# A change to a kernel

A Trainium2 kernel in Tile for eight cores. Each change is traced through the code before it is run; then its result is given, and at the end why.

## The inputs

From the reference program:

~~~python
D_MODEL = 1024
BATCH = 1
SEQ = 512
DEPTH = 2
GRID_W = 64
CTX_LEN = 256
ROPE_THETA = 10000.0
EPS = 1e-6
Q_BLOCK = 128
MLA_HEADS = 4
MLA_Q_RANK = 256
MLA_KV_RANK = 128
MLA_NOPE = 64
MLA_ROPE = 32
MLA_V = 64
DIFF_HEADS = 4
DIFF_QK = 32
DIFF_V = 2 * DIFF_QK
GQA_HEADS = 8
GQA_KV_HEADS = 2
GQA_DIM = 64
GQA_GROUP = GQA_HEADS // GQA_KV_HEADS
MIX_WIDTH = MLA_HEADS * MLA_V + DIFF_HEADS * DIFF_V + GQA_HEADS * GQA_DIM
FFN_HIDDEN = -(-8 * D_MODEL // (3 * 256)) * 256
IN_SIZES = (
    MLA_Q_RANK,
    MLA_KV_RANK + MLA_ROPE,
    DIFF_HEADS * 2 * DIFF_QK,
    DIFF_HEADS * 2 * DIFF_QK,
    DIFF_HEADS * DIFF_V,
    GQA_HEADS * GQA_DIM,
    GQA_KV_HEADS * GQA_DIM,
    GQA_KV_HEADS * GQA_DIM,
)
IN_WIDTH = sum(IN_SIZES)
MLA_SCALE = 1.0 / math.sqrt(MLA_NOPE + MLA_ROPE)
DIFF_SCALE = 1.0 / math.sqrt(DIFF_QK)
GQA_SCALE = 1.0 / math.sqrt(GQA_DIM)
kernel_name = "hymba_style_mla_diff_gqa_dit_block"
_drawn_inputs = setup_float32
def setup_float32(seed: int = 0) -> dict:
    key = jax.random.key(0)
    ks = iter(jax.random.split(key, 32))
    def nrm(shape, scale):
        return jax.random.normal(next(ks), shape, jnp.float32) * scale
    def gain(shape):
        return 1.0 + 0.05 * jax.random.normal(next(ks), shape, jnp.float32)
    D = D_MODEL
    return {
        "x": nrm((BATCH, SEQ, D), 1.0),
        "c": nrm((BATCH, D), 1.0),
        "ctx": nrm((BATCH, CTX_LEN, D), 1.0),
        "c_ctx": nrm((D,), 1.0),
        "w_ada": nrm((DEPTH, D, 6 * D), 0.5 * D ** -0.5),
        "b_ada": nrm((DEPTH, 6 * D), 0.01),
        "g_attn_pre": gain((DEPTH, D)),
        "g_attn_post": gain((DEPTH, D)),
        "w_in": nrm((DEPTH, D, IN_WIDTH), D ** -0.5),
        "g_mla_q": gain((DEPTH, MLA_Q_RANK)),
        "w_mla_qb": nrm((DEPTH, MLA_Q_RANK, MLA_HEADS * (MLA_NOPE + MLA_ROPE)), MLA_Q_RANK ** -0.5),
        "g_mla_kv": gain((DEPTH, MLA_KV_RANK)),
        "w_mla_kvb": nrm((DEPTH, MLA_KV_RANK, MLA_HEADS * (MLA_NOPE + MLA_V)), MLA_KV_RANK ** -0.5),
        "lambda_q1": nrm((DEPTH, DIFF_QK), 0.1),
        "lambda_k1": nrm((DEPTH, DIFF_QK), 0.1),
        "lambda_q2": nrm((DEPTH, DIFF_QK), 0.1),
        "lambda_k2": nrm((DEPTH, DIFF_QK), 0.1),
        "g_diff_sub": gain((DEPTH, DIFF_V)),
        "g_gqa_q": gain((DEPTH, GQA_DIM)),
        "g_gqa_k": gain((DEPTH, GQA_DIM)),
        "w_out": nrm((DEPTH, MIX_WIDTH, D), MIX_WIDTH ** -0.5),
        "g_ffn_pre": gain((DEPTH, D)),
        "g_ffn_post": gain((DEPTH, D)),
        "w_ffn_gate": nrm((DEPTH, D, FFN_HIDDEN), D ** -0.5),
        "w_ffn_up": nrm((DEPTH, D, FFN_HIDDEN), D ** -0.5),
        "w_ffn_down": nrm((DEPTH, FFN_HIDDEN, D), FFN_HIDDEN ** -0.5),
    }
def setup_float32(seed=0):
    import zlib
    import numpy as np
    out = dict(_drawn_inputs(seed))
    spreads = {}
    factors = {'g_attn_pre': 3.248,
     'g_attn_post': 2.794,
     'g_mla_q': 8.0,
     'g_mla_kv': 7.177,
     'lambda_q1': 7.352,
     'lambda_k1': 8.0,
     'lambda_q2': 7.781,
     'lambda_k2': 6.442,
     'g_diff_sub': 3.172,
     'g_gqa_q': 8.0,
     'g_gqa_k': 8.0,
     'g_ffn_post': 2.901}
    for name, (base, spread) in spreads.items():
        noise = np.random.default_rng([zlib.crc32(name.encode()), seed]).standard_normal(out[name].shape)
        drawn = base * np.exp(spread * noise) if base else spread * noise
        out[name] = __import__('jax').numpy.asarray(drawn.astype(out[name].dtype))
    for name, factor in factors.items():
        out[name] = (out[name] * factor).astype(out[name].dtype)
    return out
def setup_inputs():
    return {k: jnp.asarray(v).astype(jnp.bfloat16) for k, v in setup_float32(0).items()}
~~~

## The kernel

This version passes the check below. Parts that the changes do not touch are left out, as marked.

~~~python
import math
import numpy as np
import concourse.bass as bass
from concourse import mybir
BF = mybir.dt.bfloat16
H16 = mybir.dt.float16
F32 = mybir.dt.float32
ACT = mybir.ActivationFunctionType
ALU = mybir.AluOpType
AX = mybir.AxisListType
RG = [list(range(8))]
D = 1024
T = 96
NL = 64
EPS = 1e-6
MLA_SCALE = 1.0 / math.sqrt(96)
# ... lines 17 to 47 left out
def kernel(tc, ins, outs):
    nc = tc.nc
    V, S, G, PE = nc.vector, nc.scalar, nc.gpsimd, nc.tensor
# ... lines 51 to 55 left out
    with ExitStack() as es:
        P1 = es.enter_context(tc.sbuf_pool(name="persist", bufs=1))
        PW = es.enter_context(tc.sbuf_pool(name="weights", bufs=1))
        WK = es.enter_context(tc.sbuf_pool(name="work", bufs=1))
        PS = es.enter_context(tc.psum_pool(name="ps", bufs=2))
        def big(dt=F32):
            n = 512 if dt == F32 else 1024
            return PS.tile([128, 2, n], dt, name="big", tag="big", bufs=2)
        def st(dt=F32):
            return PS.tile([128, 512 if dt == F32 else 1024], dt, name="st", tag="st", bufs=4)
        def touch(dst, src):
            G.tensor_copy(dst, src)
        def exchange(pairs, n_sems=None, **kw):
            with tc.collective(
                replica_groups=RG, shared_outs=[o for o, _, _ in pairs], sems=len(pairs)
            ) as cc:
                incs = []
                for (o, i, pat), sem in zip(pairs, cc.sems):
                    incs.append(cc.remote_dma_broadcast_einops(o, i, remote_sem=sem, **pat))
                for (o, i, pat), sem, inc in zip(pairs, cc.sems, incs):
                    cc.wait_inc(sem, inc, acquire=[o])
        AG = dict(repeat="R p f -> S p R f")
        AGV = dict(repeat="R b t f -> S (R t) b f")
        A2A = dict(rearrange="R p S f -> S p R f")
        c2 = P1.tile([128, 2], BF, name="c2")
        nc.scalar.dma_start(out=c2[:, 0:1], in_=ins["c"][0].unsqueeze(1))
        nc.scalar.dma_start(out=c2[:, 1:2], in_=ins["c_ctx"].unsqueeze(1))
        vga = P1.tile([16, 128], BF, name="vga")
        nc.scalar.dma_start(out=vga[:], in_=ins["g_attn_pre"].rearrange("l (b p) -> (l b) p", p=128))
        tc.keep_in_program_order(S.preload_act_table_set("silu_and_others"))
# ... lines 86 to 96 left out
        identh = P1.tile([128, 128], H16, name="identh")
        nc.sync.dma_start(out=identh[:], in_=eye[:, :])
# ... lines 99 to 115 left out
        W_GROUPS = [
            ("kv1", [(256, 160), (1696, 256)]),
            ("kv2", [(672, 512)]),
            ("dq", [(416, 256)]),
            ("qa", [(0, 256)]),
            ("gq", [(1184, 512)]),
        ]
        def load_w_in(l, names, gate=None, tiles=None, skip=None):
            res = tiles if tiles is not None else {}
            src = ins["w_in"][l].rearrange("(k p) n -> p k n", p=128)
            for nm, parts in W_GROUPS:
# ... lines 127 to 133 left out
                for i, (c0, w) in enumerate(parts):
# ... lines 135 to 137 left out
                    for k in (0, 4) if w >= 512 else (0,):
# ... lines 139 to 141 left out
                        nc.sync.dma_start(out=t[:, k:ke, o : o + w], in_=src[:, k:ke, c0 : c0 + w])
# ... lines 143 to 145 left out
        def load_mla(l):
            wqb = PW.tile([128, 2, 384], BF, name=f"wqb{l}", tag="wqb")
            nc.sync.dma_start(out=wqb[:], in_=ins["w_mla_qb"][l].rearrange("(k p) n -> p k n", p=128))
            wkvb = PW.tile([128, 512], BF, name=f"wkvb{l}", tag="wkvb")
            nc.sync.dma_start(out=wkvb[:], in_=ins["w_mla_kvb"][l])
            return wqb, wkvb
        def load_w_out(l, gate):
# ... lines 153 to 155 left out
            src = ins["w_out"][l].rearrange("(k p) n -> p k n", p=128)
            for h in range(4):
                nc.sync.dma_start(out=t[:, 2 * h : 2 * h + 2], in_=src[:, 2 * h : 2 * h + 2])
            return t
        def load_ffn(l, gate):
# ... lines 161 to 167 left out
            touch(wd[0:1, 0:3, 0:1], gate.to_broadcast([1, 3, 1]) if False else gate.unsqueeze(1).to_broadcast([1, 3, 1]))
# ... lines 169 to 171 left out
        def load_ada(l, c0, c1, gate):
            touch(ada[l][0:1, c0 : c0 + 1], gate)
            nc.sync.dma_start(out=ada[l][:, c0:c1], in_=ins["w_ada"][l, :, c0:c1])
# ... lines 175 to 178 left out
        V.tensor_copy(ident[:], identh[:])
# ... lines 180 to 182 left out
        ktx = P1.tile([128, 8, 3, T], H16, name="KTX")
        V.memset(ktd[64:128], 0.0)
        V.memset(ktx[64:128], 0.0)
        ones = P1.tile([128, 128], BF, name="ones")
        V.memset(ones[:], 1.0)
        blk = P1.tile([128, 128], BF, name="blk")
        V.memset(blk[:], 0.0)
        V.memset(blk[0:64, 0:64], 1.0)
        V.memset(blk[64:128, 64:128], 1.0)
        epst = P1.tile([128, 1], F32, name="epst")
        V.memset(epst[:], EPS)
        vad = P1.tile([128, 6, 256], H16, name="VAD")
        vax = P1.tile([128, 6, 384], H16, name="VAX")
        ckt = P1.tile([128, 8, T], H16, name="CKT")
        ksd = P1.tile([64, 4, T], H16, name="KSD")
        ksx = P1.tile([64, 3, T], H16, name="KSX")
        qt = P1.tile([128, 10, 2 * T], H16, name="QT")
# ... lines 200 to 206 stand in the diff
        lsum = P1.tile([128, 2, 2], F32, name="lsum")
        lexp = P1.tile([128, 2, 2], F32, name="lexp")
        nlam = P1.tile([128, 2], F32, name="nlam")
        comb = P1.tile([128, 2, 96], H16, name="comb")
        gdsl = P1.tile([128, 2], F32, name="gdsl")
        def setup_rope():
            V.tensor_scalar(gq_b[:, :, 0], gq_b[:, :, 0], GQA_SCALE, None, ALU.mult)
            for l in range(2):
                for w in range(2):
                    V.tensor_mul(gtab[:, l, w, 0:64], rope[:, 64:128], gq_b[:, l, w])
                    V.tensor_mul(gtab[:, l, w, 64:96], rope[:, 128:160], gq_b[:, l, w, 32:64])
                    V.tensor_mul(gtab[:, l, w, 96:128], rope[:, 160:192], gq_b[:, l, w, 0:32])
            V.tensor_scalar(ropeq[:], rope[:, 0:64], DIFF_SCALE, None, ALU.mult)
        def setup_lam():
# ... lines 221 to 223 left out
            for l in range(2):
                li = 0.8 - 0.6 * math.exp(-0.3 * l)
                V.tensor_scalar(gdsl[:, l : l + 1], gds[:, l : l + 1], 1.0 - li, None, ALU.mult)
            S.activation(lexp[:], lsum[:], ACT.Exp)
            for l in range(2):
# ... lines 229 to 232 left out
                for w, o in ((64, 0), (32, 64)):
                    for q in range(128 // w):
                        p0 = w * q
                        blkI = identh[p0 : p0 + w, p0 : p0 + w]
                        dst = comb[p0 : p0 + w, l, o : o + w]
                        if q % 2 == 0:
                            G.tensor_copy(dst, blkI)
                        else:
                            V.tensor_scalar(dst, blkI, nl[p0 : p0 + w], None, ALU.mult)
        sc2 = P1.tile([128, 2], H16, name="sc2")
        S.activation(sc2[:], c2[:], ACT.Silu)
        tc.keep_in_program_order(S.preload_act_table_set("natural_log_exp_and_others"))
# ... lines 245 to 253 left out
        def ada_out(ps, nb, nm):
# ... lines 255 to 258 left out
            exchange([(ma[:], mp[:], AG)])
            return ma
        def ada_send(b0, nb, nm):
            ps = st()
            ada_mm(ps, b0, b0 + nb, b0)
            return ada_out(ps, nb, nm)
        def ada_recv(ma, b0, nb):
            mflat = mods[:, b0 : b0 + nb].rearrange("p b c -> p (b c)")
            V.tensor_reduce(out=mflat, in_=ma[:].rearrange("p r f -> p f r"), axis=AX.X, op=ALU.add)
            V.tensor_add(
                mods[:, b0 : b0 + nb], mods[:, b0 : b0 + nb],
                bT[:, b0 : b0 + nb].unsqueeze(2).to_broadcast([128, nb, 2]),
# ... lines 271 to 274 left out
        def spread(dst, src, nq):
            G.tensor_copy(dst[:, :, 0:NL], src[:, :, 0:1].to_broadcast([128, 8, NL]))
            if nq > NL:
                G.tensor_copy(dst[:, :, NL:T], src[:, :, 1:2].to_broadcast([128, 8, T - NL]))
        def prep_A(l, which):
# ... lines 280 to 284 left out
            V.tensor_mul(t[:], t[:], g.unsqueeze(2).to_broadcast([128, 8, 2]))
            ax = P1.tile([128, 8, T], H16, name="Ax", tag="Ax", bufs=1)
            bx = P1.tile([128, 8, T], H16, name="Bx", tag="Bx", bufs=1)
# ... lines 288 to 291 left out
        def prep_G(l, which):
# ... lines 293 to 296 left out
            V.tensor_mul(t[:], mod(l, part), g.unsqueeze(2).to_broadcast([128, 8, 2]))
# ... lines 298 to 300 left out
        def rstd_from(ps_ap, n, shape, nm, dt=F32):
            lnv = WK.tile(shape, F32, name=f"ln_{nm}", tag="s2k", bufs=6)
            S.activation(lnv[:], ps_ap, ACT.Ln, bias=epst[0 : shape[0]], scale=1.0 / n)
            r = WK.tile(shape, dt, name=f"rs_{nm}", tag="s2k", bufs=6)
            S.activation(r[:], lnv[:], ACT.Exp, scale=-0.5)
            return r
        def warm(ps, n):
            for _ in range(n):
                PE.matmul(ps[:, 0:512], lhsT=identh[:], rhs=wz[:], start=True, stop=True)
            return ps
        def sumsq_T(src, nq, nm):
            sq = WK.tile([128, 8, T], BF, name="sqT", tag="sqT", bufs=2)
            for h in range(2):
                S.activation(sq[:, 4 * h : 4 * h + 4, 0:nq], src[:, 4 * h : 4 * h + 4], ACT.Square)
            ps = warm(st(), 5)
# ... lines 316 to 327 left out
        load_w_in(0, ["kv2"], None, w_in[0])
        ma0 = ada_send(0, 16, "a0")
        g0 = sent["mp"][0:1, 0:1]
        load_w_in(0, ["kv1", "dq"], g0, w_in[0])
        load_vg()
        mla_w[0] = load_mla(0)
        load_w_in(0, ["qa"], g0, w_in[0])
        load_small()
        G.memset(qt[:], 0.0)
# ... lines 337 to 341 left out
        V.tensor_copy(xT[:], xv)
        rs0 = sumsq_T(xT[:], T, "attn")
        vps = big(BF)
        PE.transpose(vps[:, 0, 0:96], vb[:], ident[0:96, 0:96])
        PE.transpose(vps[:, 0, 96:112], vga[:], ident[0:16, 0:16])
        vecA = P1.tile([128, 112], F32, name="vecA")
        V.tensor_copy(vecA[:], vps[:, 0, 0:112])
        vecB = P1.tile([128, 54], F32, name="vecB")
        bT = vecA[:, 0:96]
        def gvec(i, l):
            return vecA[:, 96 + 8 * l : 104 + 8 * l] if i == 0 else vecB[:, 16 * i - 16 + 8 * l : 16 * i - 8 + 8 * l]
        def load_vecB():
# ... lines 354 to 368 stand in the diff
        def mla_trans(l, parts):
            wqb, wkvb, wv = parts
            wkT = P1.tile([64, 4, 128], H16, name=f"wkT{l}", tag="wkT")
            wqT = P1.tile([64, 4, 256], H16, name=f"wqT{l}", tag="wqT")
            tp, tq = st(H16), st(H16)
            for h in range(4):
                PE.transpose(tp[0:64, 128 * h : 128 * h + 128], wkvb[:, 128 * h : 128 * h + 64], identh[:])
            for h in range(4):
                for k in range(2):
                    PE.transpose(
                        tq[0:64, 256 * h + 128 * k : 256 * h + 128 * k + 128],
                        wqb[:, k, 96 * h : 96 * h + 64], identh[:],
                    )
            V.tensor_copy(wkT[:], tp[0:64, 0:512].rearrange("p (h c) -> p h c", h=4))
            S.copy(wqT[:], tq[0:64, 0:1024].rearrange("p (h c) -> p h c", h=4))
            return wqT, wkT
        def mla_prod(l, parts):
            wqT, wkT = parts
            cps = [st(), st()]
            for k in range(2):
                for h in range(4):
                    PE.matmul(
                        cps[k][:, 128 * h : 128 * h + 128], lhsT=wqT[:, h, 128 * k : 128 * k + 128],
                        rhs=wkT[:, h], start=True, stop=True,
                    )
            wc = P1.tile([128, 2, 512], H16, name=f"wc{l}", tag="wc")
            S.copy(wc[:, 0], cps[0][:])
            S.copy(wc[:, 1], cps[1][:])
            return wc
        wc = {}
        t0 = WK.tile([128, 8, T], F32, name="nm_t", tag="t32")
        for k0, k1, e in ((0, 5, V), (5, 8, G)):
            e.tensor_mul(t0[:, k0:k1], xT[:, k0:k1], rs0[:].unsqueeze(1).to_broadcast([128, k1 - k0, T]))
# ... lines 402 to 404 left out
        V.tensor_mul(a0s[:], a0s[:], gvec(0, 0).unsqueeze(2).to_broadcast([128, 8, 2]))
        h0 = WK.tile([128, 8, T], H16, name="hT", tag="hT")
        b0s = mod(0, 0)
        for k in (6, 7):
            for sg_, (c0, c1) in enumerate(((0, NL), (NL, T))):
                S.activation(
                    h0[:, k, c0:c1], t0[:, k, c0:c1], ACT.Identity, scale=a0s[:, k, sg_ : sg_ + 1],
                    bias=b0s[:, k, sg_ : sg_ + 1],
                )
        for k0, k1, e in ((0, 2, V), (4, 6, G), (2, 4, V)):
            for sg_, (c0, c1) in enumerate(((0, NL), (NL, T))):
                w = (128, k1 - k0, c1 - c0)
                e.tensor_mul(t0[:, k0:k1, c0:c1], t0[:, k0:k1, c0:c1], a0s[:, k0:k1, sg_ : sg_ + 1].to_broadcast(w))
            for sg_, (c0, c1) in enumerate(((0, NL), (NL, T))):
                w = (128, k1 - k0, c1 - c0)
                e.tensor_add(h0[:, k0:k1, c0:c1], t0[:, k0:k1, c0:c1], b0s[:, k0:k1, sg_ : sg_ + 1].to_broadcast(w))
        mla_parts = {}
        def add_norm(ys, l, which, nq, nxt, hook=None):
# ... lines 423 to 425 left out
            sq = WK.tile([128, 8, nq], BF, name="sqT", tag="sqT", bufs=2)
            hs = (slice(0, 4), slice(4, 8))
            for k0, k1, v in ys:
                S.activation(sq[:, k0:k1], v, ACT.Square)
            ps = warm(st(), 1)
# ... lines 431 to 435 left out
            def rb(r, n):
                return r[:].unsqueeze(1).to_broadcast([128, n, nq])
            def add(e, k0, k1, dst=None):
                e.tensor_add(
                    xT[:, k0:k1, 0:nq] if dst is None else dst, xT[:, k0:k1, 0:nq], u[:, k0:k1]
                )
            if nxt is None:
                xb = [WK.tile([128, 4, nq], BF, name="xb", tag="s2k", bufs=6) for _ in range(2)]
# ... lines 444 to 449 left out
            hT = WK.tile([128, 8, nq], H16, name="hT", tag="hT")
            sq = WK.tile([128, 8, nq], BF, name="sqT", tag="sqT", bufs=2)
            for h in range(2):
                V.tensor_mul(u[:, hs[h]], u[:, hs[h]], rb(rs, 4))
            add(G, 6, 8)
            add(V, 0, 4)
            add(V, 4, 6)
            for k0, k1 in ((0, 4), (4, 6), (6, 8)):
                S.activation(sq[:, k0:k1], xT[:, k0:k1, 0:nq], ACT.Square)
            for k0, k1 in ((0, 4), (4, 6), (6, 8)):
                V.tensor_mul(t[:, k0:k1], xT[:, k0:k1, 0:nq], ax[:, k0:k1, 0:nq])
            ps = warm(st(), 5)
            for k in range(8):
                PE.matmul(ps[:, 0:nq], lhsT=ones[:], rhs=sq[:, k], start=k == 0, stop=k == 7)
            rs = rstd_from(ps[:, 0:nq], D, [128, nq], "T", H16)
            if hook:
                hook()
            for h in range(2):
# ... lines 468 to 478 stand in the diff
            e.tensor_add(dst, t1[0:np_], t2[0:np_])
        def proj(t, hT, np_, w=0):
            ps = warm(st(), w)
            n = t.shape[2]
            for k in range(8):
                PE.matmul(ps[0:np_, 0:n], lhsT=hT[:, k, 0:np_], rhs=t[:, k], start=k == 0, stop=k == 7)
            return ps[0:np_]
        def stats(dst, src, scale):
            sq = WK.tile([T, 512], F32, name="sqq", tag="s2k", bufs=6)
            n = src.shape[1]
            S.activation(sq[0 : src.shape[0], 0:n], src, ACT.Square, scale=scale, accum_out=dst)
        def rstd_tok(m, nm):
            p, n = m.shape
            a_ = WK.tile([T, 16], F32, name="rt_l", tag=f"rl_{nm}")
            b_ = WK.tile([T, 16], F32, name="rt_r", tag=f"rr_{nm}")
            S.activation(a_[0:p, 0:n], m, ACT.Ln, bias=epst[0:p])
            S.activation(b_[0:p, 0:n], a_[0:p, 0:n], ACT.Exp, scale=-0.5)
            return b_
        for l in range(2):
            nq = T if l == 0 else NL
            W = w_in[l]
            vsd = WK.tile([T, 256], H16, name="vsd", tag="vsd")
            vsx = WK.tile([T, 384], H16, name="vsx", tag="vsx")
# ... lines 502 to 518 stand in the diff
            V.tensor_copy(ksd[:], tpb[0:64, 0 : 4 * T].rearrange("p (s t) -> p s t", s=4))
            exchange(
                [
                    (ktd[0:64].rearrange("p r s t -> p r (s t)"), ksd[:].rearrange("p s t -> p (s t)"), AG),
                    (vad[:], vsd[:].rearrange_multi_partition("(b t) f -> b t f", b=6), AGV),
                ]
# ... lines 525 to 546 stand in the diff
                for h in range(2):
                    V.tensor_copy(
                        qt[32 * h : 32 * h + 32, 2:6, o + w * h : o + w * h + w], ta[32 * h : 32 * h + 32, 0:4, a0 : a0 + w]
                    )
            rope_apply(kr[:, 0:32].unsqueeze(1), a[:, 128:160].unsqueeze(1), CCs, SSs, 1, T, V)
            rope_apply(
                heads(kr[:, 320:448], 2), gkn[:], gtab[:, l, 1, 0:64], gtab[:, l, 1, 64:128], 2, T, V
            )
            tpa = big(H16)[:, 0]
            PE.transpose(tpa[:, 0:T], ckn[:], identh[0:T, 0:T])
            for i, c0 in enumerate((0, 320, 384)):
                PE.transpose(tpa[0:64, T * (i + 1) : T * (i + 2)], kr[:, c0 : c0 + 64], identh[0:T, 0:T])
            cs = WK.tile([128, T], H16, name="cs", tag="cs")
# ... lines 560 to 590 stand in the diff
                mq, mq2 = st(), st()
                for k in range(2):
                    PE.matmul(
                        mq2[0:nq, 0:128], lhsT=qaT[:, k, 0:nq], rhs=heads(wqb[:, k], 4)[:, :, 64:96],
                        start=k == 0, stop=k == 1,
                    )
                for h in range(4):
                    for k in range(2):
                        PE.matmul(
                            mq[:, nq * h : nq * h + nq], lhsT=wc[l][:, k, 128 * h : 128 * h + 128],
                            rhs=qaT[:, k, 0:nq], start=k == 0, stop=k == 1,
                        )
                mqv = mq[:, 0 : 4 * nq].rearrange("p (h u t) -> p u h t", u=2, h=2)
                rope_apply(heads(qr[0:nq, 0:128], 4), heads(mq2[0:nq, 0:128], 4), CCs[0:nq], SSs[0:nq], 4, nq, V)
                accs["mqv"] = mqv
            def mla_ql():
                mqv = accs.pop("mqv")
                for o, a0, w in segs:
                    S.copy(ql[:, :, o : o + 2 * w].rearrange("p u (h t) -> p u h t", h=2), mqv[:, :, :, a0 : a0 + w])
            def mla_cols():
                tm = st(H16)[0:32].rearrange("p (s t) -> p s t", t=128)
                for h in range(4):
                    PE.transpose(tm[:, h, 0:nq], qr[0:nq, 32 * h : 32 * h + 32], identh[0:nq, 0:nq])
                for o, a0, w in segs:
                    V.tensor_copy(
                        qt[0:32, 0:2, o : o + 2 * w].rearrange("p u (h t) -> p u h t", h=2),
# ... lines 617 to 647 stand in the diff
                w_out[0] = load_w_out(0, g1)
            def next_loads_b():
                g2 = sent["mp"][0:1, 0:1]
                ffn_w[0] = load_ffn(0, g2)
                w_in[1] = load_w_in(1, ["kv1", "kv2"], g2)
                mla_w[1] = load_mla(1)
            def next_loads_c(g3):
                ada[1] = WK.tile([128, 6144], BF, name="ada1", tag="rv")
                for h in range(3):
                    load_ada(1, 2048 * h, 2048 * h + 2048, g3)
                load_w_in(1, ["dq", "qa", "gq"], g3, w_in[1])
                w_out[1] = load_w_out(1, g3)
# ... lines 660 to 665 left out
            CC = {0: 2, 1: 7, 2: 8, 3: 11, 4: 14}
            GRP = {"m": (0, 3), "d": (3, 9), "g0": (9, 12), "g1": (12, 15)}
            grp_of = lambda u: "m" if u < 2 else ("d" if u < 6 else ("g0" if u < 8 else "g1"))
            accs, P, PT = {}, {}, {}
            has_ctx = lambda u: l == 0 and u in (1, 3, 5, 7, 8)
            def kslot(u):
                return ktx[:, :, 0] if u < 2 else (ktd[:, :, u - 2] if u < 6 else ktx[:, :, 1 + (u - 6) // 2])
            def by_block(ap):
                return ap.rearrange("p r (b t) -> p b r t", t=16)
            def scores(u):
                f = big()[:].rearrange("p a n -> p (a n)")
                for o, t0, t1 in ((f[:, 0:512], 0, NL), (f[:, 512:768], NL, T)):
                    if u < 2:
                        PE.matmul(o, lhsT=ql[:, u, 0:128], rhs=by_block(ckt[:, :, t0:t1]), start=True, stop=False)
                    PE.matmul(o, lhsT=qt[:, u, 0:128], rhs=by_block(kslot(u)[:, :, t0:t1]), start=u >= 2, stop=True)
                if has_ctx(u):
                    for hh in range(2):
                        v = u - u % 2 + hh
                        o = f[64 * hh : 64 * hh + 64, 768:1024]
                        if v < 2:
                            PE.matmul(o, lhsT=ql[:, v, 128:192], rhs=by_block(ckt[:, :, NL:T]), start=True, stop=False)
                        PE.matmul(o, lhsT=qt[:, v, 128:192], rhs=by_block(kslot(v)[:, :, NL:T]), start=v >= 2, stop=True)
                V.tensor_reduce(out=nm[:, UC[u] : UC[u] + 1], in_=f[:, 0:768], axis=AX.X, op=ALU.max, negate=True)
                if has_ctx(u):
                    cc = CC[u // 2]
                    V.tensor_reduce(out=nm[:, cc : cc + 1], in_=f[:, 768:1024], axis=AX.X, op=ALU.max, negate=True)
                P[u] = f
            def probs(u):
                f = P[u]
                P[u] = p = WK.tile([128, 1024], H16, name="p", tag="p", bufs=3)
                parts = [(0, 768, UC[u])] + ([(768, 1024, CC[u // 2])] if has_ctx(u) else [])
                for c0, c1, cc in parts:
                    S.activation(
                        p[:, c0:c1], f[:, c0:c1], ACT.Exp, bias=nm[:, cc : cc + 1], accum_out=sm[:, cc : cc + 1]
                    )
            def trans(u):
                p = P.pop(u)
                tp = PT[u]
                for b_ in range(8 if has_ctx(u) else 6):
                    PE.transpose(tp[:, 128 * b_ : 128 * b_ + 128], p[:, 128 * b_ : 128 * b_ + 128], identh[:])
            def evac(u, e):
                n = 8 if has_ctx(u) else 6
                tp = PT[u]
                PT[u] = t = WK.tile([128, 8, 128], H16, name="pts", tag="pts", bufs=3)
                (V.tensor_copy if e is V else S.copy)(t[:, 0:n].rearrange("p b q -> p (b q)"), tp[:, 0 : 128 * n])
            def pv(u):
                t = PT.pop(u)
                g = grp_of(u)
                c0 = GRP[g][0]
                if g not in accs:
                    accs[g] = st()
                acc = accs[g]
                def vcol(b_, j):
                    return vad[:, b_, 64 * j : 64 * j + 64] if j < 4 else vax[:, b_, 64 * j - 256 : 64 * j - 192]
# ... lines 720 to 726 left out
                i = UC[u] - c0
# ... lines 728 to 732 left out
                if has_ctx(u):
                    i = CC[u // 2] - c0
# ... lines 735 to 745 left out
            def norm_y(g):
                c0, c1 = GRP[g]
                acc = accs.pop(g)
                if l == 1:
                    c1 -= 2 if g == "d" else 1
                n = c1 - c0
                V.reciprocal(sm[:, c0:c1], sm[:, c0:c1])
                V.tensor_mul(
                    y[:, c0:c1], acc[:, 0 : 64 * n].rearrange("p (i d) -> p i d", d=64),
                    sm[:, c0:c1].unsqueeze(2).to_broadcast([128, n, 64]),
                )
            def to_cols(g, yp):
                c0 = GRP[g][0]
                if g == "d":
                    for p in range(2):
# ... lines 761 to 764 left out
                        if l == 0:
                            for hh in range(2):
                                q = slice(64 * hh, 64 * hh + 64)
# ... lines 768 to 770 left out
                else:
                    PE.matmul(
                        yp[:, :, 0:NL], lhsT=y[:, c0 : c0 + 2].rearrange("p i d -> p (i d)"), rhs=identh[:],
                        start=True, stop=True,
                    )
                    if l == 0:
                        for hh in range(2):
                            q = slice(64 * hh, 64 * hh + 64)
                            PE.matmul(yp[q, :, NL:T], lhsT=y[q, c0 + 2], rhs=identh[q, q], start=True, stop=True)
            def cols(g):
                if g == "m":
                    accs["yb"] = big()
                accs["y" + g] = t = accs["yb"][:, 0] if g == "m" else (accs["yb"][:, 1] if g == "g0" else st()[:])
                to_cols(g, t[:, 0 : 2 * nq].rearrange("p (c t) -> p c t", c=2))
            def d_square():
                accs["dsq"] = dsq = WK.tile([128, 2 * nq], BF, name="dsq", tag="dsq")
                S.activation(dsq[:], accs["yd"][:, 0 : 2 * nq], ACT.Square)
            def d_sum():
                PE.matmul(accs["yd"][:, 256 : 256 + 2 * nq], lhsT=blk[:], rhs=accs["dsq"][:], start=True, stop=True)
            def d_rstd():
                accs["rd"] = rstd_from(accs["yd"][:, 256 : 256 + 2 * nq], 64, [128, 2 * nq], "d")
            def d_out():
                V.scalar_tensor_tensor(
                    yT[:, 2:4].rearrange("p b t -> p (b t)"), accs["yd"][:, 0 : 2 * nq], gdsl[:, l : l + 1],
                    accs["rd"][:], ALU.mult, ALU.mult,
                )
# ... lines 797 to 803 stand in the diff
                def mods_mm(b0, b1):
                    ada_mm(accs["d"][:, 384:512], b0, b1, 16)
                def mods_send():
                    accs["ma"] = ada_out(accs["d"][:, 384:512], 32, "a1")
                def mods_recv():
                    ada_recv(accs["ma"], 16, 32)
# ... lines 810 to 835 stand in the diff
                if i == 9:
                    d_sum()
                if i + 2 < 10:
                    scores(order[i + 2])
                trans(u)
                if i == 9:
                    cols("g0")
                if i > 0:
                    pv(order[i - 1])
                for f in extra.get(i, ()):
                    f()
            wt = w_out[l]
# ... lines 848 to 862 left out
            norm_y("g1")
# ... lines 864 to 866 left out
            cols("g1")
            copy_cols("g1", 6)
            w_out_part((2, 3, 6, 7))
            if l == 0:
                def hook():
                    S.preload_act_table_set("silu_and_others")
                    mla_parts[1] = mla_scale(1)
                    warm(st(), 5)
            else:
                def hook():
                    S.preload_act_table_set("silu_and_others")
                    warm(st(), 8)
            hf = add_norm([(4 * i, 4 * i + 4, wo[:, i, 0 : 4 * nq]) for i in range(2)], l, "attn", nq, (l, "ffn"), hook)
            HF = WK.tile([128, 8, 8, nq], H16, name="HF", tag="HF", bufs=1)
# ... lines 881 to 885 left out
            for k0, k1 in HP:
# ... lines 887 to 891 left out
                pairs.append((v.rearrange("p r k t -> p r (k t)"), hf[:, k0:k1].rearrange("p k t -> p (k t)"), AG))
            exchange(pairs)
            if l == 0:
                wc[1] = mla_prod(1, mla_trans(1, mla_parts[1]))
# ... lines 896 to 900 left out
            at = WK.tile([128, 3, 8, nq], H16, name="at", tag="at", bufs=1)
# ... lines 902 to 910 left out
            def swiglu(ps, blk_, r0, r1):
                m = msz[blk_]
                sg = WK.tile([128, 512], F32, name="sg", tag="s2k", bufs=6)
                S.activation(sg[0:m, 0:n], ps[0][0:m, 0:n], ACT.Silu)
                V.tensor_mul(at[0:m, blk_, r0:r1].rearrange("p r t -> p (r t)"), sg[0:m, 0:n], ps[1][0:m, 0:n])
            for r0, r1 in hv:
                if r0 == 0:
                    b0, b1 = big(), big()
                    pss = [(b0[:, 0], b0[:, 1]), (b1[:, 0], b1[:, 1]), (st(), st())]
# ... lines 920 to 933 left out
            S.preload_act_table_set("natural_log_exp_and_others")
            MP = ((0, 4), (4, 6), (6, 8))
            sbf = WK.tile([128, 64 * nq], H16, name="sb", tag="HF", bufs=1)
            rvf = WK.tile([128, 64 * nq], H16, name="rv", tag="rv", bufs=1)
# ... lines 938 to 943 left out
            for i, (m0, m1) in enumerate(MP):
                for m in range(m0, m1):
                    for hi_, (r0, r1) in enumerate(hv):
                        ps = st()
# ... lines 948 to 953 left out
                        src = ps[:, 0:n].rearrange("p (r t) -> p r t", t=nq)
                        if (m + hi_) % 2 == 0:
                            V.tensor_copy(sb[i][:, r0:r1, m - m0], src)
                        else:
                            S.copy(sb[i][:, r0:r1, m - m0], src)
            exchange(
# ... lines 960 to 967 left out
            for i, (m0, m1) in enumerate(MP):
                fs.append((m0, m1, st()[:, 0 : (m1 - m0) * nq]))
                for R in range(8):
                    PE.matmul(
                        fs[i][2], lhsT=identh[:], rhs=rv[i][:, R].rearrange("p m t -> p (m t)"),
                        start=R == 0, stop=R == 7,
                    )
            hT = add_norm(fs, l, "ffn", nq, (1, "attn") if l == 0 else None)
# ... lines 976 to 979 left out
        for h in range(2):
            ps = st(BF)
            for k in range(4):
                PE.transpose(ps[0:NL, 128 * k : 128 * k + 128], hT[h][:, k], ident[:])
            t = WK.tile([NL, 512], BF, name="ot", tag="s2k", bufs=6)
            (S.copy if h == 0 else V.tensor_copy)(t[:], ps[0:NL, 0:512])
            ot.append(t)
        exchange([(oa[:, h], ot[h][:], AG) for h in range(2)])
# ... lines 988 to 991 left out
~~~

## The check

Each version is built for the chip and then run in the instruction-level simulator with its race detector on. The run must end, and the outputs must be finite and agree with the reference within bounds. A version can fail by a data race, a semaphore race, a deadlock, NaN or inf, wrong values, a read of memory that it has not written, or a refusal by the build. The simulator fills memory that was never written with NaN and refuses most reads of bytes that still belong to an earlier tile. Tile gives a tile its slot at its first write; tiles of one tag take their slots in the order in which the code first writes them, while other ready work may be reordered; a deadlock over slots is found when the kernel is built. The race detector takes semaphore waits and drains, with what follows from them, as order. Queue order serves between TensorE's matmuls and transposes, except in the row-tile case below; on another engine it does not order a compute instruction's write after an earlier compute instruction's read, whatever the distance. It also counts as data races, when nothing orders them, two engines on one PSUM bank and 32-partition quadrant, reads included; two matmuls from different row tiles of one tiling mode into one bank and quadrant; and two Pool instructions in which different Q7 cores both read or both write the same 16 partitions, the cores being counted from each operand's start partition. A wait on an engine's compute instruction covers its earlier compute instructions. Most reads of SBUF or PSUM bytes last written under another tensor's name are refused, padding included.

## Change 1, to the kernel above

~~~diff
--- before.py
+++ after.py
@@ -200,7 +200,7 @@
         ql = P1.tile([128, 2, 2 * T], H16, name="QL")
         kr = P1.tile([T, 448], H16, name="kr")
         V.memset(kr[:, 32:64], 0.0)
-        gtab = P1.tile([T, 2, 2, 128], H16, name="gtab")
+        gtab = P1.tile([T, 2, 2, 128], F32, name="gtab")
         ropeq = P1.tile([T, 64], F32, name="ropeq")
         CCs, SSs = rope[:, 0:32], rope[:, 32:64]
         lprod = P1.tile([128, 2, 2, 32], F32, name="lprod")
@@ -354,15 +354,21 @@
             t = st(BF)
             PE.transpose(t[:, 0:54], vg[:], ident[0:54, 0:54])
             V.tensor_copy(vecB[:], t[:, 0:54])
+            V.tensor_scalar(vecB[:, 48:52], vecB[:, 48:52], MLA_SCALE, None, ALU.mult)
         def mla_scale(l):
             wqr, wkr = mla_w[l]
             wqb = P1.tile([128, 2, 384], H16, name=f"wqs{l}", tag="wqs")
             wkvb = P1.tile([128, 512], H16, name=f"wks{l}", tag="wks")
             for k in range(2):
-                V.tensor_scalar(
-                    wqb[:, k], wqr[:, k], vecB[:, 48 + 2 * l + k : 49 + 2 * l + k], MLA_SCALE, ALU.mult, ALU.mult
-                )
-            V.tensor_scalar(wkvb[:], wkr[:], vecB[:, 52 + l : 53 + l], None, ALU.mult)
+                gk = vecB[:, 48 + 2 * l + k : 49 + 2 * l + k]
+                if l == 0:
+                    S.activation(wqb[:, k], wqr[:, k], ACT.Copy, scale=gk)
+                else:
+                    V.tensor_scalar(wqb[:, k], wqr[:, k], gk, None, ALU.mult)
+            if l == 0:
+                S.activation(wkvb[:], wkr[:], ACT.Copy, scale=vecB[:, 52 + l : 53 + l])
+            else:
+                V.tensor_scalar(wkvb[:], wkr[:], vecB[:, 52 + l : 53 + l], None, ALU.mult)
             wv = P1.tile([128, 4, 64], H16, name=f"wv{l}", tag="wv")
             G.tensor_copy(wv[:], wkvb[:].rearrange("p (h d) -> p h d", h=4)[:, :, 64:128])
             return wqb, wkvb, wv
@@ -468,11 +474,11 @@
                 V.tensor_mul(t[:, hs[h]], t[:, hs[h]], rb(rs, 4))
                 V.tensor_add(hT[:, hs[h]], t[:, hs[h]], bx[:, hs[h], 0:nq])
             return hT
-        def rope_apply(dst, src, cc, ss, n, np_, e):
+        def rope_apply(dst, src, cc, ss, n, np_, e, dt=F32):
             d = src.shape[2]
             h = d // 2
-            t1 = WK.tile([T, n, d], H16, name="rp1", tag="s2k", bufs=6)
-            t2 = WK.tile([T, n, d], H16, name="rp2", tag="s2k", bufs=6)
+            t1 = WK.tile([T, n, d], dt, name="rp1", tag="s2k", bufs=6)
+            t2 = WK.tile([T, n, d], dt, name="rp2", tag="s2k", bufs=6)
             V.tensor_mul(t1[0:np_], src, cc.unsqueeze(1).to_broadcast([np_, n, d]))
             V.tensor_mul(t2[0:np_, :, 0:h], src[:, :, h:d], ss[:, 0:h].unsqueeze(1).to_broadcast([np_, n, h]))
             V.tensor_mul(t2[0:np_, :, h:d], src[:, :, 0:h], ss[:, h:d].unsqueeze(1).to_broadcast([np_, n, h]))
@@ -502,17 +508,21 @@
             hT = h0 if l == 0 else hT
             def heads(ap, h):
                 return ap.rearrange("p (h d) -> p h d", h=h)
-            b = proj(W["kv2"], hT, T, 4)
+            b = proj(W["kv2"], hT, T, 8 if l == 0 else 4)
             a = proj(W["kv1"], hT, T)
+            dq = proj(W["dq"], hT, nq)
             if l == 0:
                 setup_rope()
-            rope_apply(heads(kr[:, 64:320], 8), heads(b[:, 0:256], 8), CCs, SSs, 8, T, V)
+            rope_apply(heads(kr[:, 64:320], 8), heads(b[:, 0:256], 8), CCs, SSs, 8, T, V, H16)
             S.copy(vsd[:], b[:, 256:512])
             stat = WK.tile([T, 3], F32, name="stat", tag="stat")
             stats(stat[:, 0:1], a[:, 0:128], 128**-0.5)
             for g in range(2):
                 stats(stat[:, 1 + g : 2 + g], a[:, 160 + 64 * g : 224 + 64 * g], 0.125)
             rk = rstd_tok(stat[:], "k")
+            if l == 0:
+                load_vecB()
+                mla_parts[0] = mla_scale(0)
             tpb = big(H16)[:, 0]
             for s in range(4):
                 PE.transpose(tpb[0:64, T * s : T * s + T], kr[:, 64 + 64 * s : 128 + 64 * s], identh[0:T, 0:T])
@@ -525,22 +535,18 @@
             )
             if l == 0:
                 load_w_in(0, ["gq"], ksd[0:1, 0, 0:1], w_in[0])
-            dq = proj(W["dq"], hT, nq)
             segs = ((0, 0, NL), (128, NL, T - NL))[: 2 if l == 0 else 1]
             st8 = WK.tile([T, 16], F32, name="st8", tag="st8")
             qr = WK.tile([T, 896], H16, name="qr", tag="qr")
-            rope_apply(heads(qr[0:nq, 128:384], 8), heads(dq[:, 0:256], 8), ropeq[0:nq, 0:32], ropeq[0:nq, 32:64], 8, nq, V)
+            rope_apply(heads(qr[0:nq, 128:384], 8), heads(dq[:, 0:256], 8), ropeq[0:nq, 0:32], ropeq[0:nq, 32:64], 8, nq, V, H16)
             ta = big(H16)[0:64, 0].rearrange("p (s t) -> p s t", t=128)
             for p in range(4):
                 PE.transpose(ta[:, p, 0:nq], qr[0:nq, 128 + 64 * p : 192 + 64 * p], identh[0:nq, 0:nq])
             if l == 1:
                 prep_A(1, "ffn")
-            else:
-                load_vecB()
-                mla_parts[0] = mla_scale(0)
             ckn = WK.tile([T, 128], H16, name="ckn", tag="ckn")
             V.tensor_scalar(ckn[:], a[:, 0:128], rk[:, 0:1], None, ALU.mult)
-            gkn = WK.tile([T, 2, 64], H16, name="gkn", tag="gkn")
+            gkn = WK.tile([T, 2, 64], F32, name="gkn", tag="gkn")
             V.tensor_mul(gkn[:], heads(a[:, 160:288], 2), rk[:, 1:3].unsqueeze(2).to_broadcast([T, 2, 64]))
             S.copy(vsx[:, 256:384], a[:, 288:416])
             for o, a0, w in segs:
@@ -560,31 +566,11 @@
             V.tensor_copy(cs[:], tpa[:, 0:T])
             V.tensor_copy(ksx[:], tpa[0:64, T : 4 * T].rearrange("p (s t) -> p s t", s=3))
             wqb, _, wv = mla_parts[l]
-            vm = st()
-            PE.matmul(vm[0:T, 0:256], lhsT=cs[:], rhs=wv[:].rearrange("p h d -> p (h d)"), start=True, stop=True)
-            S.copy(vsx[:, 0:256], vm[0:T, 0:256])
-            exchange(
-                [
-                    (ckt[:], cs[:], AG),
-                    (ktx[0:64].rearrange("p r s t -> p r (s t)"), ksx[:].rearrange("p s t -> p (s t)"), AG),
-                    (vax[:], vsx[:].rearrange_multi_partition("(b t) f -> b t f", b=6), AGV),
-                ]
-            )
-            qa = proj(W["qa"], hT, nq)
-            stats(st8[0:nq, 8:9], qa[:, 0:256], 1.0 / 16)
-            rqa = rstd_tok(st8[0:nq, 8:9], "qa")
-            qan = WK.tile([T, 256], H16, name="qan", tag="qan")
-            S.activation(qan[0:nq], qa[:, 0:256], ACT.Copy, scale=rqa[0:nq, 0:1])
-            qaT = WK.tile([128, 2, T], H16, name="qaT", tag="qaT")
-            def qa_cols():
-                qtp = st(H16)
-                for k in range(2):
-                    PE.transpose(qtp[:, T * k : T * k + nq], qan[0:nq, 128 * k : 128 * k + 128], identh[0:nq, 0:nq])
-                S.copy(qaT[:, :, 0:nq], qtp[:, 0 : 2 * T].rearrange("p (k t) -> p k t", k=2)[:, :, 0:nq])
             def gq_proj():
-                gq = accs["gq"] = proj(W["gq"], hT, nq)
+                accs["gq"] = proj(W["gq"], hT, nq)
+            def gq_stats():
                 sqq = WK.tile([T, 512], F32, name="sqq", tag="s2k", bufs=6)
-                S.activation(sqq[0:nq], gq, ACT.Square, scale=0.125)
+                S.activation(sqq[0:nq], accs["gq"], ACT.Square, scale=0.125)
                 V.tensor_reduce(out=st8[0:nq, 0:8], in_=heads(sqq[0:nq], 8), axis=AX.X, op=ALU.add)
                 accs["rq"] = rstd_tok(st8[0:nq, 0:8], "q")
             def mla_q():
@@ -617,31 +603,33 @@
                         tm[:, 0:4, a0 : a0 + w].rearrange("p (h u) t -> p u h t", h=2),
                     )
             def gq_rope():
-                gqn = WK.tile([T, 8, 64], H16, name="gqn", tag="s2k", bufs=6)
+                gqn = WK.tile([T, 8, 64], F32, name="gqn", tag="s2k", bufs=6)
                 gq, rq = accs.pop("gq"), accs.pop("rq")
                 V.tensor_mul(gqn[0:nq], heads(gq, 8), rq[0:nq, 0:8].unsqueeze(2).to_broadcast([nq, 8, 64]))
                 cc, ss = gtab[0:nq, l, 0, 0:64], gtab[0:nq, l, 0, 64:128]
-                t1 = WK.tile([T, 8, 64], H16, name="rp1", tag="s2k", bufs=6)
-                t2 = WK.tile([T, 8, 64], H16, name="rp2", tag="s2k", bufs=6)
-                G.tensor_mul(t1[0:nq], gqn[0:nq], cc.unsqueeze(1).to_broadcast([nq, 8, 64]))
-                for c0, c1 in ((0, 32), (32, 0)):
-                    G.tensor_mul(
-                        t2[0:nq, :, c0 : c0 + 32], gqn[0:nq, :, c1 : c1 + 32],
-                        ss[:, c0 : c0 + 32].unsqueeze(1).to_broadcast([nq, 8, 32]),
-                    )
-                G.tensor_add(heads(qr[0:nq, 384:896], 8), t1[0:nq], t2[0:nq])
-            def gq_cols():
+                for g in range(2):
+                    q = slice(4 * g, 4 * g + 4)
+                    t1 = WK.tile([T, 4, 64], F32, name="rp1", tag="s2k", bufs=6)
+                    t2 = WK.tile([T, 4, 64], F32, name="rp2", tag="s2k", bufs=6)
+                    G.tensor_mul(t1[0:nq], gqn[0:nq, q], cc.unsqueeze(1).to_broadcast([nq, 4, 64]))
+                    for c0, c1 in ((0, 32), (32, 0)):
+                        G.tensor_mul(
+                            t2[0:nq, :, c0 : c0 + 32], gqn[0:nq, q, c1 : c1 + 32],
+                            ss[:, c0 : c0 + 32].unsqueeze(1).to_broadcast([nq, 4, 32]),
+                        )
+                    G.tensor_add(heads(qr[0:nq, 384:896], 8)[:, q], t1[0:nq], t2[0:nq])
+            def gq_cols(g):
                 accs["tb"] = tb = st(H16)[0:64].rearrange("p (s t) -> p s t", t=128)
-                for h in range(8):
-                    PE.transpose(tb[:, h, 0:nq], qr[0:nq, 384 + 64 * h : 448 + 64 * h], identh[0:nq, 0:nq])
-            def gq_copy():
+                for h in range(4):
+                    c0 = 384 + 256 * g + 64 * h
+                    PE.transpose(tb[:, h, 0:nq], qr[0:nq, c0 : c0 + 64], identh[0:nq, 0:nq])
+            def gq_copy(g):
                 tb = accs.pop("tb")
                 for o, a0, w in segs:
-                    for par in range(2):
-                        S.copy(
-                            qt[0:64, 6 + par : 10 : 2, o : o + 2 * w].rearrange("p g (h t) -> p g h t", h=2),
-                            tb[:, par:8:2, a0 : a0 + w].rearrange("p (g h) t -> p g h t", h=2),
-                        )
+                    S.copy(
+                        qt[0:64, 6 + 2 * g : 8 + 2 * g, o : o + 2 * w].rearrange("p r (h t) -> p r h t", h=2),
+                        tb[:, 0:4, a0 : a0 + w].rearrange("p (h r) t -> p r h t", r=2),
+                    )
             def next_loads():
                 g1 = ckt[0:1, 0, 0:1]
                 load_ada(0, 2048, 6144, g1)
@@ -797,7 +785,7 @@
             def copy_cols(g, c):
                 S.copy(yT[:, c : c + 2].rearrange("p b t -> p (b t)"), accs["y" + g][:, 0 : 2 * nq])
             extra = {
-                1: [mla_cols], 3: [gq_cols], 5: [lambda: norm_y("d")], 7: [lambda: cols("d"), lambda: norm_y("m")],
+                0: [mla_q], 1: [mla_cols, gq_stats, gq_rope], 3: [lambda: gq_cols(0)], 5: [lambda: norm_y("d"), lambda: gq_cols(1)], 7: [lambda: cols("d"), lambda: norm_y("m")],
                 8: [d_square, lambda: cols("m"), lambda: norm_y("g0")],
             }
             if l == 0:
@@ -810,26 +798,44 @@
                     prep_G(0, "attn")
                     prep_A(0, "ffn")
                 next_loads()
+                def prod0():
+                    wc[0] = mla_prod(0, mtr)
+                extra[0] = [prod0, mla_q, gq_proj]
                 extra[2] = [lambda: mods_mm(16, 27), setup_lam]
                 extra[3] += [lambda: mods_mm(27, 38)]
                 extra[4] = [lambda: mods_mm(38, 48), mods_send, next_loads_b]
             scores(order[0])
-            qa_cols()
+            vm = st()
+            PE.matmul(vm[0:T, 0:256], lhsT=cs[:], rhs=wv[:].rearrange("p h d -> p (h d)"), start=True, stop=True)
+            S.copy(vsx[:, 0:256], vm[0:T, 0:256])
+            exchange(
+                [
+                    (ckt[:], cs[:], AG),
+                    (ktx[0:64].rearrange("p r s t -> p r (s t)"), ksx[:].rearrange("p s t -> p (s t)"), AG),
+                    (vax[:], vsx[:].rearrange_multi_partition("(b t) f -> b t f", b=6), AGV),
+                ]
+            )
+            qa = proj(W["qa"], hT, nq)
+            stats(st8[0:nq, 8:9], qa[:, 0:256], 1.0 / 16)
+            rqa = rstd_tok(st8[0:nq, 8:9], "qa")
+            qan = WK.tile([T, 256], H16, name="qan", tag="qan")
+            S.activation(qan[0:nq], qa[:, 0:256], ACT.Copy, scale=rqa[0:nq, 0:1])
+            qaT = WK.tile([128, 2, T], H16, name="qaT", tag="qaT")
+            qtp = st(H16)
+            for k in range(2):
+                PE.transpose(qtp[:, T * k : T * k + nq], qan[0:nq, 128 * k : 128 * k + 128], identh[0:nq, 0:nq])
+            S.copy(qaT[:, :, 0:nq], qtp[:, 0 : 2 * T].rearrange("p (k t) -> p k t", k=2)[:, :, 0:nq])
             if l == 0:
                 mtr = mla_trans(0, mla_parts[0])
             scores(order[1])
-            gq_proj()
-            gq_rope()
+            if l == 1:
+                gq_proj()
             for i, u in enumerate(order):
                 probs(u)
-                if i == 0:
-                    if l == 0:
-                        wc[0] = mla_prod(0, mtr)
-                    mla_q()
                 if i == 1:
                     mla_ql()
-                if i == 4:
-                    gq_copy()
+                if i in (4, 6):
+                    gq_copy(i // 2 - 2)
                 if i > 0:
                     evac(order[i - 1], S if i in (3, 5, 7) else V)
                 PT[u] = st(H16)
~~~

### Trace

1. The hunks, in order.
 - `gtab` becomes F32: 2·2·128·4 = 2048 B per partition against 1024.
 - `load_vecB` scales `vecB[:, 48:52]` by `MLA_SCALE`. `mla_scale(0)` moves to ScalarE, while l = 1 stays on VectorE.
 - `rope_apply` gets `dt=F32` for `rp1`/`rp2` (tag `s2k`, 6 slots).
 - `dq = proj(...)` moves up beside `b` and `a`. `load_vecB()` and `mla_scale(0)` move up before `tpb`. The two d ropes pass H16. `gkn` becomes F32.
 - The `vm` matmul, the `ckt`/`ktx`/`vax` exchange and the `qa` chain leave their place. `gq_proj` splits into `gq_proj` and `gq_stats`.
 - `gq_rope`, `gq_cols` and `gq_copy` work per group of four heads, in F32.
 - `extra` gains entry 0, and its entries 1, 3 and 5 change. `prod0`, `mla_q` and `gq_proj` go into `extra[0]` for l = 0. The removed block reappears after `scores(order[0])`.

2. Sizes. `gqn` [T,8,64] F32 is 2048 B, equal to `sqq` [T,512] F32, which already sits in `s2k`, so the slot does not grow. The new `rp1` in `gq_rope` is 4·64·4 = 1024 B. In `rope_apply` the n=8, d=32 calls stay H16 (512 B). The largest F32 call is n=4, d=32 or n=2, d=64, at 512 B. Growth is 1024 B for `gtab` plus 256 B for `gkn`, which is small, and the total cannot be formed.

3. Gains. Does scaling `vecB[:, 48:52]` touch any other user? `gvec` for i = 1..3 reaches columns 16·3−16+8+8 = 48 at most, exclusive. `mla_scale` reads 48+2l+k, that is 48..51 for Q, and 52+l for KV. `load_vecB` is shown called once, under `if l == 0`. The scale is therefore applied once to each Q gain, as the old second scalar did. `S.activation(..., ACT.Copy, scale=gk)` takes a [128,1] F32 per-partition scale, a form the ScalarE page of the Trainium skill allows. Closed.

4. Head mapping in `gq_copy(g)`. The old code put head par+4g+2h into slot 6+par+2g. The new view `(h r)` of `tb[:, 0:4]` has index 2h+r and `gq_cols` fills it with head 4g+index, so slot 6+2g+r gets head 4g+2h+r. The two agree. `gq_copy(i // 2 - 2)` gives 0 at i = 4 and 1 at i = 6.

5. Is each Q written before its scores? `norm_y("d")` at i=5, `norm_y("m")` at 7 and `norm_y("g0")` at 8 fit an order d, d, d, d, m, m, g0, g0, g1, g1 (the definition of `order` is left out). Unit 0 is scored at i = 2, after `mla_ql` at the top of i = 1 and `mla_cols` in `extra[1]`. Unit 6 is scored at i = 4, after `gq_copy(0)`. Unit 8 is scored at i = 6, after `gq_copy(1)`. `extra[1]` runs `gq_stats` and `gq_rope` after `gq_proj` has set `accs["gq"]`, either in `extra[0]` or before the loop for l = 1.

6. Slots of `st` (4). At projection, `b`, `a`, `dq` and the transpose tile of `load_vecB` make four, and `b` frees on its rope and the `vsd` copy.
 For l = 0, i = 0: PT[0], two `cps`, then `mq2` make four. `mq` and `gq` take the `cps` slots after the two `S.copy` into `wc`, which wait on nothing later.
 At i = 1, `mla_ql` frees `mq` and `evac` frees PT[0]; the rope in `mla_q`, at i = 0, frees `mq2`. Then PT[1], acc d, `tm` and `gq` are four.
 At i = 5: acc d, PT[5], acc m and `tb` are four; `norm_y("d")` then frees acc d.
 At i = 7: acc m, PT[7], acc g0 and `yd` are four, after `tb` was freed at i = 6. No tile waits on its own successor.

7. `s2k`: `gqn` and two pairs of `rp1`/`rp2` are five tiles, and each pair is freed by its own `G.tensor_add`. Pool reads only SBUF here (`gqn`, `gtab`), and every operand starts at partition 0, so each core keeps its own partitions. Closed.

8. Moved exchange: which reads of `ckt`, `ktx` and `vax` now stand before it? `scores(order[0])` is a d unit, so it uses `ktd` and `qt` only. `kslot(u)` for 2 ≤ u < 6 is `ktd[:, :, u - 2]`, and `u < 2` guards `ckt`. That read closes. The `ckt` gate is another one: `def next_loads():` begins `g1 = ckt[0:1, 0, 0:1]` and `load_ada(0, 2048, 6144, g1)`.

9. Where is `next_loads` called? In the last hunk the context line `next_loads()` stands at the indentation of `def mods_recv()`, under `if l == 0:`, so it is executed directly. It precedes `def prod0()` and `scores(order[0])`. The exchange holding `(ckt[:], cs[:], AG)` now follows `scores(order[0])`. Before the change that exchange stood ahead of `def gq_proj`, long before `next_loads()`. The two have swapped sides.

10. What does the call do? `load_ada` runs `touch(ada[l][0:1, c0 : c0 + 1], gate)`, and `touch` is `G.tensor_copy(dst, src)`. This is an actual Pool read of `ckt[0, 0, 0]`, not just a name. At l = 0 in program order nothing shown has written `ckt` yet. It is created by `ckt = P1.tile([128, 8, T], H16, name="CKT")`, the printed memsets around it are of `ktd[64:128]`, `ktx[64:128]`, `ones`, `blk`, `epst`, `kr` and `qt`, and its only shown writer is the exchange. `load_w_out(0, g1)` receives the same gate.

11. Could the dependency tracker place the read after the exchange? A read traced before a write is a write-after-read pair: the exchange must wait for the touch, not the other way round. So the tracker fixes the wrong order on every schedule. Nor does the tile hold bytes: a slot comes at the first write, and here the first access is a read.

12. Would the value matter? The touched element of `ada[0]` is overwritten by the DMA that follows, so a NaN would not reach an output through it. The read itself is still of never-written bytes, which the check lists as a failure. Lines 337 to 341 and others are left out and could hold a write of `ckt`; no printed line does so, and the all-gather fills all 128 partitions and all columns, so nothing printed calls for one.

13. Other moved reads. `wv` is written by `G.tensor_copy` in `mla_scale`, before `vm`. `cs` and `ksx` are written before the exchange. `vsx[:, 256:384]` is written by `S.copy` from `a`, and `vsx[:, 0:256]` from `vm`, directly before it. `qaT` is written before `mla_q`. `g2 = sent["mp"]` in `next_loads_b` comes after `mods_send`. All close.

14. Weighing. Arithmetic, heads, slots and space close. One fault remains and is certain in program order: the Pool touch in `next_loads()` reads `ckt` before its first write at l = 0. The forecast is a refused read of memory never written; a builder that instead stops on an unallocated tile is a lesser possibility.

Verdict before the run: it reads memory that it has not written, or goes out of bounds (chance of passing: 6 in 100).

### Result

The version read memory that it had not written, or went out of bounds.

~~~text
concourse.bass_interp.WorkerFailure: Worker process crashed during simulation: 1 (exit code 1), 3 (exit code 1), 4 (exit code 1), 5 (exit code 1), 6 (exit code 1), 7 (exit code 1), 8 (exit code 1)
Worker 1 raised RuntimeError: Attempt to read data for sbuf tensor CKT_147 (id: 26) accessed memory that's uninitialized
(The other workers' errors are in this exception's `raised`, and on stderr.)
~~~

## Trying a fix

Steps 8 to 12 found this fault. `CKT_147` in worker 1's error is `ckt`; the other workers' texts are not printed. Only `next_loads()` must move behind the exchange, since both gates come from `g1`. Moving that call keeps the exchange behind `scores(order[0])`, as the change wants.

~~~diff
--- before.py
+++ after.py
@@ -798,5 +798,4 @@
                     prep_G(0, "attn")
                     prep_A(0, "ffn")
-                next_loads()
                 def prod0():
                     wc[0] = mla_prod(0, mtr)
@@ -827,4 +826,5 @@
             S.copy(qaT[:, :, 0:nq], qtp[:, 0 : 2 * T].rearrange("p (k t) -> p k t", k=2)[:, :, 0:nq])
             if l == 0:
+                next_loads()
                 mtr = mla_trans(0, mla_parts[0])
             scores(order[1])
~~~

The touches now follow the exchange's `acquire` of `ckt`, so they wait for the gathered bytes. `ada[0]` is still loaded before `mods_mm(16, 27)` in `extra[2]`, and `w_out[0]` before `wt = w_out[l]`. The first version was built, so its space fits, and no tile is added; the order of first writes in the weight slots changes slightly. A race or a wrong value hidden by the early crash remains the main risk, and passing is likely. Chance of passing: 83 in 100.

The patched version passed the check.

The check passes with the call moved; the patched version was not run on a chip. The patch cures the fault: both gates again follow the gathered write of `ckt`, and the moved exchange stays. The loads of `next_loads()` lose the earlier place that the failing version gave them. The forecast says that the order of first writes in the weight slots changes; no weight tile is first written between the call's two places.

## Why change 1 failed

The deciding rule is the check's refusal of a read of bytes never written. It applies to this gate too, because `touch` is an executed `G.tensor_copy`. In the passing kernel the exchange stood ahead of the call, so its `acquire` made the read wait for the gathered bytes.

On a chip (not run) the stray value looks harmless: for `ada` the copied element is overwritten by the DMA into `ada[l][:, c0:c1]`. The gate would merely lose its delay. The touch in `load_w_out` is not printed, so for it this is likely rather than settled.

The trace in hindsight. Steps 9 and 10 decided it, and they hold. Two side remarks are false, and neither bears on the verdict. Step 1 says that `gq_rope`, `gq_cols` and `gq_copy` work in F32: only the rope's `gqn`, `rp1`, `rp2` and `gtab` do, while `qr`, the transpose tile `st(H16)` and `qt` stay H16. Step 6 lets `norm_y("d")` free acc d after `tb` at i = 5, but `extra[5]` runs `norm_y("d")` before `gq_cols(1)`, so the count of four is an upper bound there. Step 1 also leaves out the warm-up count of the `kv2` projection, 8 instead of 4 at l = 0. The 2048 B for `gqn`, the 512 B rope tiles, the bound of 48 in `vecB` and the head mapping all hold. Steps 5, 6 and 8 rested on a guessed `order`, whose definition is left out. Step 12 left open an unseen write of `ckt`; the result settles that none precedes the read. The patched version passes, so the slot counts of step 6 and the other moved reads of step 13 raise no failure.

To carry over. When an exchange is moved later in the code, search for every use of its destination, including single-element gates that only delay a load, and check that each call reading one still follows the exchange on every layer. In a tile kept across layers as `ckt` is, an early read on the first layer meets bytes never written; on a later layer it meets the bytes of the layer before.
